# A change to a kernel

A Trainium2 kernel in raw Bass. Each change is traced through the code before it is run; then its result is given, and at the end why.

## The inputs

From the reference program:

~~~python
D_MODEL = 1024
BATCH = 1
SEQ = 256
DEPTH = 1
N_Q_HEADS = 16
N_KV_HEADS = 2
HEAD_DIM = 64
Q_PER_KV = N_Q_HEADS // N_KV_HEADS
WINDOW = 128
BLOCK = 128
ROPE_THETA = 500000.0
ROPE_DIM = HEAD_DIM // 4
ATTN_W = N_Q_HEADS * HEAD_DIM
KV_W = N_KV_HEADS * HEAD_DIM
CONV_CH = D_MODEL
CONV_WIDTH = 31
D_FF = 2816
PLE_DIM = 256
EPS = 1e-6
NEG_INF = -1e30
SPLIT_SIZES = (ATTN_W, KV_W, KV_W, 2 * CONV_CH, 2 * D_MODEL)
D_IN = sum(SPLIT_SIZES)
N_MOD = 9
GLA_HEADS = 4
GLA_DK = D_MODEL // 2
GLA_DV = D_MODEL
GLA_HK = GLA_DK // GLA_HEADS
GLA_HV = GLA_DV // GLA_HEADS
GLA_RANK = 16
GLA_TAU = 16.0
GLA_CHUNK = 64
FOX_HEADS = 16
FOX_HD = D_MODEL // FOX_HEADS
FOX_W = FOX_HEADS * FOX_HD
Q_BLOCK = 128
SPLITS = (GLA_DK, GLA_DK, GLA_DV, GLA_RANK, GLA_DV, FOX_W, FOX_W, FOX_W, FOX_HEADS, D_MODEL, D_MODEL)
IN_COLS = 2 * GLA_DK + 2 * GLA_DV + GLA_RANK + 3 * FOX_W + FOX_HEADS + 2 * D_MODEL
_drawn_inputs = setup_inputs
def setup_inputs(seed=0):
    out = dict(first_inputs(seed))
    for name, value in second_inputs(seed + 1).items():
        if name != "x":
            out[name + "_2"] = value
    return out
def setup_inputs(seed=0):
    import zlib
    import numpy as np
    out = dict(_drawn_inputs(seed))
    spreads = {}
    factors = {'mix_norm': 2.753,
     'q_norm': 8.0,
     'k_norm': 8.0,
     'sinks': 32.934,
     'dw_b': 4.133,
     'conv_ln_g': 3.019,
     'conv_ln_b': 8.0,
     'ffn2_norm': 3.12,
     'ple_gate_norm': 42.515,
     'g_post_2': 12.546,
     'b_a_2': 6.257,
     'b_f_2': 64.0,
     'g_gla_2': 29.6,
     'ple_norm': 6.191,
     'w_pb_2': 4.959}
    for name, (base, spread) in spreads.items():
        noise = np.random.default_rng([zlib.crc32(name.encode()), seed]).standard_normal(out[name].shape)
        drawn = base * np.exp(spread * noise) if base else spread * noise
        out[name] = __import__('jax').numpy.asarray(drawn.astype(out[name].dtype))
    for name, factor in factors.items():
        out[name] = (out[name] * factor).astype(out[name].dtype)
    return out
~~~

## The kernel

This version passes the check below. Parts that the changes do not touch are left out, as marked.

~~~python
from contextlib import ExitStack
import concourse.bass as bass
from concourse import mybir
F32 = mybir.dt.float32
F32R = mybir.dt.float32r
BF16 = mybir.dt.bfloat16
I32 = mybir.dt.int32
ALU = mybir.AluOpType
ACT = mybir.ActivationFunctionType
AX = mybir.AxisListType.X
P = 128
S = 256
T = S // P
D = 1024
# ... lines 15 to 20 left out
RING = 8
LEAD = 2
EPS = 1e-6
# ... lines 24 to 26 left out
HD = 64
GH = 4
GDK = 128
GDV = 256
# ... lines 31 to 62 left out
def two_blocks(nc, A, consts, out):
    ctx = ExitStack()
    with ctx:
# ... lines 66 to 75 left out
        def keep(name, shape, dt=F32):
            return place(name, shape, dt)[0]
        raw, RAW0, e = place("raw", [P, RING, UNIT])
        w_lo, _, _ = place("w_lo", [P, RING, UNIT], F32R, RAW0)
        w_hi = keep("w_hi", [P, RING, UNIT], F32R)
        x = keep("x", [P, T, D])
        a_hi = keep("a_hi", [P, KC, S], F32R)
        a_lo = keep("a_lo", [P, KC, S], F32R)
        b_hi, B0, _ = place("b_hi", [P, KC, S], F32R)
        b_lo = keep("b_lo", [P, KC, S], F32R)
        m_hi, _, _ = place("m_hi", [P, D], F32R, B0)
        m_lo, _, _ = place("m_lo", [P, D], F32R, B0 + 8192)
        GT, GT0, _ = place("GT", [P, 3, D])
        const = keep("const", [P, C_GLA])
        onesr = keep("onesr", [P, P], F32R)
        identb = keep("identb", [P, P], BF16)
        maskD = keep("maskD", [P, P], BF16)
        maskWD = keep("maskWD", [P, 2 * P], BF16)
        par = keep("par", [P, KC, NROW])
        csil = keep("csil", [P, KC])
        gain0 = keep("gain0", [P, KC])
        modA = keep("modA", [P, 3, KC])
        modB = keep("modB", [P, 3, KC])
        gq = keep("gq", [P, HD])
        gk = keep("gk", [P, HD])
        sinkb = keep("sinkb", [P, NH])
        bfb = keep("bfb", [P, NH])
        baT = keep("baT", [P, GH])
        wa2 = keep("wa2", [16, 512])
        ss = keep("ss", [P, 2])
        rstd = keep("rstd", [P, 2])
        pss = keep("pss", [P, 2])
        prs = keep("prs", [P, 2])
        rt = keep("rt", [P, 3, 36])
# ... lines 110 to 115 stand in the diff
        ARENA2 = at[0]
        ada = keep("ada", [P, 3, D])
        acc_m = keep("acc_m", [P, 2, D])
        brow = keep("brow", [1, D])
# ... lines 120 to 123 left out
        h, _, _ = place("h", [P, T, D], F32, HB)
# ... lines 125 to 127 left out
        prow, _, e = place("prow", [NROW, D], F32, ARENA)
# ... lines 129 to 133 left out
        qkv, Q0, e = place("qkv", [P, T, 1280], F32, e)
        gates, _, e = place("gates", [P, T, 2 * D], F32, e)
# ... lines 136 to 139 left out
        lnb, _, e = place("lnb", [P, 2, S], F32, e)
        lnt, _, _ = place("lnt", [P, 3, S], F32, B0)
        qsq, _, e = place("qsq", [P, T, 18, HD], F32, B0)
# ... lines 143 to 147 left out
        kdup, _, e = place("kdup", [P, T, 2, 2, HD], F32, e)
# ... lines 149 to 165 left out
        ga_ss, _, e = place("ga_ss", [P, 5, 8], F32, e)
# ... lines 167 to 171 left out
        ya, _, e = place("ya", [P, GH, S], F32, e)
        la, _, e = place("la", [P, GH, S], F32, e)
# ... lines 174 to 176 left out
        qd, _, e = place("qd", [P, GH * S], F32, e)
# ... lines 178 to 184 left out
        oat, _, e = place("oat", [P, T, D], F32, e)
        ps = ctx.enter_context(nc.psum_tensor("ps", [P, 8, 512], F32))
# ... lines 187 to 195 left out
        def sem(name):
            if name not in sems:
                sems[name] = ctx.enter_context(nc.semaphore(name))
            return sems[name]
        units = []
        MIX = [("conv", 0), ("conv", 1), ("qkv", 0), ("qkv", 1), ("qkv", 2), ("conv", 2), ("conv", 3)]
# ... lines 202 to 207 stand in the diff
            for i in range(0, KC, 2):
                if c1 is None:
# ... lines 210 to 213 left out
        def row_units(W):
            v = W.rearrange("(c p) n -> p c n", p=P)
            first = len(units)
            for i in range(W.shape[0] // P):
                units.append(([v[:, i:i + 1, :]], 1, D))
# ... lines 219 to 227 left out
        for kind, j in MIX:
            if kind == "conv":
                cols_units(w_in, CA + j * HALF, 512, CB + j * HALF)
            elif kind == "qkv":
# ... lines 232 to 252 left out
        count = [0] * RING
        need = []
        for u in range(NU):
            count[u % RING] += 16 * len(units[u][0])
            need.append(count[u % RING])
# ... lines 258 to 266 left out
        NORM = {"f0": 0, "mix": 1, "f1": 2, "gate": 3, "f2": 4, "mix2": 5, "f3": 6}
        TURN = {"f0": 0, "mix": 1, "att": 2, "merge": 3, "f1": 4, "gate": 5, "f2": 6, "mix2": 7, "oa": 8, "att2": 9, "merge2": 10, "f3": 11}
        ONE_ROW = ["dw_b", "conv_ln_g", "conv_ln_b", "mix_norm", "ffn2_norm", "ple_gate_norm", "c_2"]
        MADE = {"merge": 0, "f2": 1, "mix2": 2, "oa": 3, "merge2": 4, "f3": 5}
        FOLDED = ["f0", "mix", "f1", "gate"]
        SCALE_ROW = {"mix": ("mix_norm", 0), "f1": ("ffn2_norm", 0), "gate": ("ple_gate_norm", 0)}
        def gain(key, c):
            if key == "f0":
                return gain0[:, c:c + 1]
            r = ROW[SCALE_ROW[key]]
# ... lines 277 to 282 stand in the diff
        POOL_CH = [0, 4]
        VECT_CH = [2, 6]
# ... lines 285 to 306 left out
        def _(sp):
            def load_unit(u):
# ... lines 309 to 311 left out
                dst = raw[:, u % RING, 0:nk * n].rearrange("p (c n) -> p c n", c=nk)
                if len(src) == 1:
                    sp.dma_start(dst, src[0]).then_inc(landed[u % RING], 16)
                else:
                    sp.dma_start(dst[:, :, 0:n // 2], src[0]).then_inc(landed[u % RING], 16)
                    sp.dma_start(dst[:, :, n // 2:n], src[1]).then_inc(landed[u % RING], 16)
# ... lines 318 to 329 left out
        def _(pool):
            w_ada = A["w_ada_2"][0].rearrange("(c p) n -> c p n", p=P)
            def load_ada(i0, i1):
                for i in range(i0, i1):
# ... lines 334 to 336 left out
                    pool.dma_start(ada[:, i % 3, :], w_ada[k, :, m * D:(m + 1) * D]).then_inc(sem(f"ada_landed{i % 3}"), 16)
            def load_brow(g):
# ... lines 339 to 341 left out
                pool.dma_start(brow[:, :], A["b_ada_2"][0:1, m * D:(m + 1) * D]).then_inc(sem("brow_landed"), 16)
# ... lines 343 to 350 left out
            for dst, src in ((gq, "q_norm"), (gk, "k_norm"), (sinkb, "sinks"), (bfb, "b_f_2")):
                pool.dma_start(dst[:, :], A[src][0].partition_broadcast(P)).then_inc(sem("small_landed"), 16)
# ... lines 353 to 361 left out
            for g in range(2):
                c = POOL_CH[g]
                for k in range(1, TAPS):
# ... lines 365 to 368 left out
                    pool.tensor_tensor(y[:, c:c + 2, :], y[:, c:c + 2, :], prod[:, j % 2, :, :], ALU.add).then_inc(sem("pool_step"), 1)
# ... lines 370 to 380 left out
        def _(act):
            def hi_part(u):
                _, nk, n = units[u]
# ... lines 384 to 389 stand in the diff
                    if q == 0:
                        for i in range(XQ):
# ... lines 392 to 396 left out
                    act.activation(junk[:, t, :], x[:, t, :], ACT.Square, accum_out=ss[:, t:t + 1]).then_inc(sem("ss_ready"), 1)
            def turned_hi(key, hi=a_hi, units_between=False, cs=range(KC)):
                k = TURN[key]
                for c in cs:
# ... lines 401 to 405 left out
                    if key in FOLDED:
                        i = act.activation(hi[:, c, :], src, ACT.Copy, scale=gain(key, c))
                    elif key in MODS:
                        g = MODS[key]
                        i = act.activation(hi[:, c, :], src, ACT.Identity, scale=modA[:, g, c:c + 1], bias=modB[:, g, c:c + 1])
# ... lines 411 to 413 left out
            def post_squares(key, junk, end=None):
                for t in range(T):
                    if end is not None and t == 0:
                        act.wait_ge(sem("first_tile"), POST[key] + 1)
                    elif end is not None:
                        act.wait_ge(used, end)
                    act.activation(junk[:, t, :], wide(t), ACT.Square, accum_out=pss[:, t:t + 1]).then_inc(sem("pss_ready"), 1)
            def ffn_part(f):
                up, dn = ffn[f]
                for j in range(UPB):
                    w.to(up + 4 * j + 6)
                    if j == 0 and f < 2:
                        act.wait_ge(sem("rstd_ready"), NORM[FFN[f]] + 1)
                    if j == 0 and f == 0:
                        act.wait_ge(sem("par_ready"), 1)
                        act.activation(csil[:, :], par[:, :, ROW[("c_2", 0)]], ACT.Silu).then_inc(sem("csil_ready"), 1)
# ... lines 430 to 433 left out
                    for t in range(T):
                        if j >= 2:
                            act.wait_ge(sem("hid_ready"), f * UPB + j - 1)
                        act.activation(sg[:, j % 2, t, :], acc(t, j % 2)[:, 0:HALF], ACT.Silu,
# ... lines 438 to 443 stand in the diff
                    act.activation(m_hi[:, :], acc_m[:, (3 * f + 2) % 2, :], ACT.Copy).then_inc(sem("gate_hi"), 1)
                w.to(dn + FC + 3)
# ... lines 446 to 449 left out
            def weigh2(i):
# ... lines 451 to 458 left out
                for q in range(nh):
                    act.activation(pr2[:, i % 2, q * L:(q + 1) * L], ps[:, 4, q * L:(q + 1) * L], ACT.Exp, bias=s[:, 1, q:q + 1],
# ... lines 461 to 470 left out
            def products(n, limit=2 * TAP2):
                for i in range(made[0], min(made[0] + n, limit)):
# ... lines 473 to 480 left out
                    else:
# ... lines 482 to 484 left out
                        ins = act.activation(prod[:, j % 2, half, :], src, ACT.Copy, scale=par[:, c, k:k + 1])
                    ins.then_inc(sem("conv_product"), 1)
                made[0] = max(made[0], min(made[0] + n, limit))
            def weigh(i):
# ... lines 489 to 498 left out
                for q in range(nh):
                    act.activation(pr[:, i % 2, q * L:(q + 1) * L], ps[:, 4, q * L:(q + 1) * L], ACT.Exp, bias=s[:, 1, q:q + 1],
                                   scale=qs[:, n, h0 + q:h0 + q + 1], accum_out=s[:, 2, q:q + 1]).then_inc(sem("a1_exp"), 1)
                act.wait_ge(sem("a1_sink"), i + 1)
                act.activation(s[:, 3, 0:nh], s[:, 4, 0:nh], ACT.Exp).then_inc(sem("a1_exp"), 1)
# ... lines 504 to 514 left out
            turned_hi("f0", units_between=True)
            w.to(4)
            norm_squares("f0", h)
# ... lines 518 to 529 stand in the diff
                    act.activation(uT[:, 2 * j:2 * j + 2, TAPS - 1:], ps[:, 4 + j % 2, :].rearrange("p (c n) -> p c n", c=2),
                                   ACT.Copy).then_inc(sem("uT_ready"), 1)
                if A0 - 3 <= slot <= A0:
                    c = slot - A0 + 3
                    act.wait_ge(sem("q_turned"), c + 1)
                    act.activation(qT[:, 2 * c:2 * c + 2, :].rearrange("p c n -> p (c n)"), ps[:, Q_BANKS[c], :], ACT.Copy)\
                       .then_inc(sem("qT_ready"), 1)
                if 0 <= a < NG:
# ... lines 538 to 543 stand in the diff
                act.wait_ge(used, M1 + slot + 1)
                if p == 0:
                    act.wait_ge(sem("rstd_ready"), NORM["mix"] + 1)
                for t in range(T):
                    r = rstd[:, t:t + 1]
                    if kind == "conv":
                        if j >= 2:
                            act.wait_ge(sem("cub_ready"), j - 1)
                        act.activation(csg[:, j % 2, t, :], acc(t, p % 2)[:, HALF:], ACT.Sigmoid, scale=r).then_inc(sem("csg_ready"), 1)
                    elif kind == "qkv":
                        n = 512 if j < 2 else 256
                        act.activation(qkv[:, t, 512 * j:512 * j + n], acc(t, p % 2)[:, 0:n], ACT.Copy, scale=r).then_inc(sem("mix_evac"), 1)
                    else:
                        act.activation(gates[:, t, 512 * j:512 * j + 512], acc(t, p % 2), ACT.Copy, scale=r).then_inc(sem("mix_evac"), 1)
# ... lines 558 to 561 left out
                products(6)
            products(2 * TAP2)
            for half in range(2):
# ... lines 565 to 575 stand in the diff
                g, b = ROW[("conv_ln_g", 0)], ROW[("conv_ln_b", 0)]
                act.activation(cf[:, c, :], y[:, c, :], ACT.Silu, scale=par[:, c, g:g + 1], bias=par[:, c, b:b + 1]).then_inc(sem("cf_ready"), 1)
# ... lines 578 to 593 left out
            act.wait_ge(sem("rstd_ready"), NORM["gate"] + 1)
            w.to(u_pg + KC + 2)
            act.activation(st[:, 0, 0, 0:T], rstd[:, :], ACT.Sigmoid)
            w.to(u_pg + KC + 3)
            for t in range(T):
                if t == 0:
                    act.wait_ge(sem("first_tile"), 1)
# ... lines 601 to 613 stand in the diff
                    act.wait_ge(sem("alow_turned"), 1)
                    act.activation(alT[:, :], ps[0:16, 6, 0:S], ACT.Copy).then_inc(sem("alT_ready"), 1)
                    act.wait_ge(sem("nf_ready"), 1)
                    act.activation(lf[:, 1, :, :], lf[:, 1, :, :], ACT.Exp).then_inc(sem("act_step"), 1)
                    act.wait_ge(sem("act_step"), 1)
                    act.activation(lf[:, 1, :, :], lf[:, 1, :, :], ACT.Ln, bias=1.0).then_inc(sem("lnf_ready"), 1)
                if b in (2, 3):
                    act.wait_ge(sem("z_turned"), b - 1)
                    dst = (qa if b == 2 else ka)[:, :, :].rearrange("p h n -> p (h n)")
                    act.activation(dst, ps[:, 4:6, :].rearrange("p b n -> p (b n)"), ACT.Copy).then_inc(sem("qka_ready"), 1)
                if b == 3:
                    act.wait_ge(sem("na_ready"), 1)
                    act.activation(la[:, :, :], la[:, :, :], ACT.Exp).then_inc(sem("act_step"), 1)
                    act.wait_ge(sem("act_step"), 2)
                    act.activation(la[:, :, :], la[:, :, :], ACT.Ln, bias=1.0).then_inc(sem("lna_ready"), 1)
                if 8 <= b <= 11:
                    act.wait_ge(sem("z_turned"), b - 5)
                    dst = qb if b < 10 else kb
                    for i in range(2):
                        h0 = 8 * (b % 2) + 2 * i
                        act.activation(dst[:, h0:h0 + 2, :].rearrange("p h n -> p (h n)"), ps[0:AUG, 4 + i, :], ACT.Copy)\
                           .then_inc(sem("qkb_act"), 1)
            w.to(M2 + 4)
            for b in range(13):
                u1 = u_mix2[b + 1]
                if b >= 5:
                    w.to(u1 + 1)
                    act.wait_ge(sem("diff_ready"), b - 4)
                    act.activation(dd[:, :, :], dd[:, :, :], ACT.Exp, scale=1.0 / 16.0).then_inc(sem("decay_ready"), 1)
# ... lines 643 to 646 left out
                for t in range(T):
# ... lines 648 to 650 left out
                    elif b in (1, 2):
                        if b == 2:
                            act.wait_ge(sem("z_turned"), 1)
                        i = act.activation(zt[:, t, :], src, ACT.Copy, scale=GDK ** -0.5 if b == 1 else 1.0)
                    elif b in (3, 4):
                        i = act.activation(va[:, t, 512 * (b - 3):512 * (b - 2)], src, ACT.Copy)
                    elif b in (5, 6):
                        i = act.activation(ra[:, t, 512 * (b - 5):512 * (b - 4)], src, ACT.Silu)
                    elif b in (7, 8, 9, 10):
                        act.wait_ge(sem("z_turned"), b - 5)
                        i = act.activation(aug[:, t, :, 0:HD], src.rearrange("p (h d) -> p h d", d=HD), ACT.Copy,
                                           scale=HD ** -0.5 if b < 9 else 1.0)
# ... lines 663 to 673 stand in the diff
                for t in range(T):
                    act.activation(gates2[:, t, 512 * b:512 * b + 512], acc(t, b % 2), ACT.Copy).then_inc(sem("gates2_evac"), 1)
# ... lines 676 to 690 left out
            for half in range(2):
                for t in range(T):
# ... lines 693 to 707 stand in the diff
                _, nk, n = units[u]
                dve.wait_ge(hi_ready, u + 1)
# ... lines 710 to 713 left out
            def then(ins):
                steps[0] += 1
                ins.then_inc(sem("dve_step"), 1)
                dve.wait_ge(sem("dve_step"), steps[0])
            def rsqrt(dst, src, scale, tmp, signal=None, count=0):
                v, a = tmp[0], tmp[1]
                then(dve.tensor_scalar(v, src, scale, EPS, ALU.mult, ALU.add))
                then(dve.tensor_scalar(dst.bitcast(I32), v.bitcast(I32), -0.5, 1597463007.0, ALU.mult, ALU.add))
                for n in range(3):
                    then(dve.tensor_tensor(a, dst, dst, ALU.mult))
                    then(dve.scalar_tensor_tensor(a, a, -0.5, v, ALU.mult, ALU.mult))
                    i = dve.scalar_tensor_tensor(dst, a, 1.5, dst, ALU.add, ALU.mult)
                    if n == 2 and signal is not None:
                        i.then_inc(signal, 1)
# ... lines 728 to 733 stand in the diff
                row_scales(key)
                for n in range(2):
                    for t in range(T):
                        c = slice(512 * n, 512 * (n + 1))
                        dve.tensor_scalar(h[:, t, c], x[:, t, c], rstd[:, t:t + 1], None, ALU.mult).then_inc(sem("h_ready"), 1)
            def folded_norm(key):
                turned_lo(key)
                row_scales(key)
# ... lines 742 to 748 stand in the diff
                        c = slice(512 * n, 512 * (n + 1))
                        dve.scalar_tensor_tensor(x[:, t, c], acc(t, n), factor, x[:, t, c], ALU.mult, ALU.add).then_inc(sem("x_ready"), 1)
            def turned_lo(key, hi=a_hi, lo=a_lo, units_between=False, cs=range(KC)):
                k = TURN[key]
                for c in cs:
# ... lines 754 to 760 left out
                    elif key in MODS:
                        g = MODS[key]
                        then(dve.tensor_scalar(shifted(c), src, modA[:, g, c:c + 1], modB[:, g, c:c + 1], ALU.mult, ALU.add))
# ... lines 764 to 805 left out
            def hidden_lo(f, j):
                dve.wait_ge(sem("hid_hi_ready"), f * UPB + j + 1)
                dst, hf = (b[:, 2 * j:2 * j + 2, :].rearrange("p c n -> p (c n)") for b in (hid_lo, hid_hi))
                dve.tensor_tensor(dst, ps[:, 4 + j % 2, :], hf.bitcast(F32), ALU.subtract).then_inc(sem("hid_lo_ready"), 1)
            def ada_products(i0, n):
                for i in range(i0, i0 + n):
# ... lines 812 to 819 left out
                    else:
                        dve.wait_ge(sem("ada_used"), i)
                        ins = dve.scalar_tensor_tensor(acc_m[:, m % 2, :], ada[:, i % 3, :], csil[:, k:k + 1], acc_m[:, m % 2, :],
                                                       ALU.mult, ALU.add)
                    ins.then_inc(sem("ada_used"), 1)
                    if m % 3 == 2 and k == KC - 1:
# ... lines 826 to 828 left out
                        dve.tensor_tensor(acc_m[0:1, m % 2, :], acc_m[0:1, m % 2, :], brow[:, :], ALU.add).then_inc(sem("brow_used"), 1)
# ... lines 830 to 832 left out
            def take_mods(key, j):
                for m in MOD_AT.get((key, j), ()):
                    dve.wait_ge(sem("mod_summed"), m + 1)
                    g, kind = m // 3, m % 3
                    if kind == 0:
                        i = dve.tensor_tensor(modB[:, g, :], ps[:, 6, 0:KC], par[:, :, ROW[("b_ada_2", m)]], ALU.add)
                    elif kind == 1:
                        r = ROW[("g_pre_2", g)]
                        then(dve.tensor_tensor(modA[:, g, :], ps[:, 6, 0:KC], par[:, :, ROW[("b_ada_2", m)]], ALU.add))
                        i = dve.scalar_tensor_tensor(modA[:, g, :], modA[:, g, :], 1.0, par[:, :, r], ALU.add, ALU.mult)
# ... lines 843 to 848 left out
            def add_post(key):
                n = POST[key]
                g = GT[:, MODS[key], :]
# ... lines 852 to 858 stand in the diff
                dve.wait_ge(sem("post_made"), 2 * n)
                dve.tensor_tensor(x[:, 1, :], x[:, 1, :], h[:, 1, :], ALU.add).then_inc(sem("x_ready"), 2)
                dve.wait_ge(sem("x_ready"), x_count[key])
            x_count = {"f2": 20, "mix2": 24, "f3": 28}
            def heaviest2(i):
# ... lines 864 to 868 left out
                then(dve.tensor_reduce(s[:, 0, 0:nh], src, AX, ALU.max))
                dve.tensor_scalar(s[:, 1, 0:nh], s[:, 0, 0:nh], -1.0, None, ALU.mult).then_inc(sem("a2_bias"), 1)
            def take_values2(i):
# ... lines 872 to 874 left out
                then(dve.reciprocal(s[:, 5, 0:nh], s[:, 2, 0:nh]))
                dve.wait_ge(sem("a2_values"), i + 1)
                dst = oat[:, n, h0 * HD:(h0 + nh) * HD].rearrange("p (h d) -> p h d", d=HD)
                src = ps[:, 5, 0:nh * HD].rearrange("p (h d) -> p h d", d=HD)
                dve.tensor_tensor(dst, src, s[:, 5, 0:nh].unsqueeze(2).to_broadcast([P, nh, HD]), ALU.mult).then_inc(sem("a2_evict"), 1)
            def heaviest(i):
# ... lines 881 to 887 left out
                then(dve.tensor_reduce(s[:, 0, 0:nh], src, AX, ALU.max))
                then(dve.tensor_tensor(s[:, 0, 0:nh], s[:, 0, 0:nh], nqs[:, n, h0:h0 + nh], ALU.mult))
                dve.tensor_tensor(s[:, 1, 0:nh], s[:, 0, 0:nh], nsink[:, h0:h0 + nh], ALU.min).then_inc(sem("a1_bias"), 1)
                dve.wait_ge(sem("a1_bias"), i + 1)
                dve.tensor_tensor(s[:, 4, 0:nh], sinkb[:, h0:h0 + nh], s[:, 1, 0:nh], ALU.add).then_inc(sem("a1_sink"), 1)
            def take_values(i):
# ... lines 894 to 899 left out
                dst = qkv[:, n, h0 * HD:(h0 + nh) * HD].rearrange("p (h d) -> p h d", d=HD)
                src = ps[:, 5, 0:nh * HD].rearrange("p (h d) -> p h d", d=HD)
                dve.tensor_tensor(dst, src, s[:, 5, 0:nh].unsqueeze(2).to_broadcast([P, nh, HD]), ALU.mult).then_inc(sem("a1_evict"), 1)
            tapped = [0]
            def conv(n, limit=2 * TAP2):
                for i in range(tapped[0], min(tapped[0] + n, limit)):
# ... lines 906 to 913 left out
                    if k == 0:
                        r = ROW[("dw_b", 0)]
                        ins = dve.tensor_scalar(part, src, par[:, c, 0:1], par[:, c, r:r + 1], ALU.mult, ALU.add)
                    else:
                        dve.wait_ge(sem("conv_step"), i - 1)
                        ins = dve.scalar_tensor_tensor(y[:, c, :] if k == TAPS - 1 else part, src, par[:, c, k:k + 1], part, ALU.mult, ALU.add)
                    ins.then_inc(sem("conv_step"), 1)
                tapped[0] = max(tapped[0], min(tapped[0] + n, limit))
            def gate_product(buf, part, done, t):
                dve.tensor_tensor(buf[:, t, part * D:(part + 1) * D], wide(t), buf[:, t, part * D:(part + 1) * D], ALU.mult)\
                   .then_inc(sem(done), 1)
            def merge(buf, done):
                for n in range(2):
                    a, b = slice(512 * n, 512 * (n + 1)), slice(D + 512 * n, D + 512 * (n + 1))
                    for t in range(T):
                        dve.tensor_tensor(buf[:, t, b], behind(t)[:, a], buf[:, t, b], ALU.mult).then_inc(sem(done), 1)
                    for t in range(T):
                        dve.wait_ge(sem(done), 2 * n + t + 1)
                        dve.tensor_tensor(buf[:, t, a], buf[:, t, a], buf[:, t, b], ALU.add).then_inc(sem("h_ready"), 1)
            dve.wait_ge(sem("gain0_turned"), 1)
            dve.tensor_copy(gain0[:, :], ps[:, 1, 0:KC]).then_inc(sem("gain0_ready"), 1)
            dve.wait_ge(sem("gain0_ready"), 1)
# ... lines 936 to 941 stand in the diff
            dve.tensor_copy(maskD[:, :], const[:, C_D:C_D + P]).then_inc(sem("mask_ready"), 1)
            dve.tensor_copy(maskWD[:, 0:P], const[:, C_W:C_W + P]).then_inc(sem("mask_ready"), 1)
# ... lines 944 to 948 left out
            folded_norm("mix")
            dve.memset(uT[:, :, 0:TAPS - 1], 0.0).then_inc(sem("uT_ready"), 1)
# ... lines 951 to 964 stand in the diff
                    r = rs36[:, 18 * t:18 * t + NH]
                    dve.tensor_scalar(qs[:, t, :], r, HD ** -0.5, None, ALU.mult).then_inc(sem("qs_ready"), 1)
                    dve.tensor_scalar(nqs[:, t, :], r, -HD ** -0.5, None, ALU.mult).then_inc(sem("qs_ready"), 1)
                    kn = zt_[:, NH:, :]
                    then(dve.tensor_tensor(kn, kn, rs36[:, 18 * t + NH:18 * t + 18].unsqueeze(2).to_broadcast([P, 2, HD]), ALU.mult))
                    dve.tensor_tensor(zt_[:, 0:NH, :], zt_[:, 0:NH, :], gq[:, :].unsqueeze(1).to_broadcast([P, NH, HD]), ALU.mult)
                    then(dve.tensor_tensor(kn, kn, gk[:, :].unsqueeze(1).to_broadcast([P, 2, HD]), ALU.mult))
                elif part == 4:
# ... lines 973 to 978 left out
                    then(i)
                else:
                    for t in range(T):
                        dve.tensor_tensor(z[:, t, :, 0:8], rope[:, t, 0, :, :], rope[:, t, 1, :, :], ALU.subtract)
                        i = dve.tensor_tensor(z[:, t, :, 8:16], rope[:, t, 2, :, :], rope[:, t, 3, :, :], ALU.add)
                    then(i)
                    for t in range(T):
                        for g in range(2):
                            dve.tensor_copy(kdup[:, t, g, :, :], z[:, t, NH + g, :].unsqueeze(1).to_broadcast([P, 2, HD])).then_inc(sem("qk_ready"), 1)
                    dve.memset(kTz[:, :, :, :], 0.0).then_inc(sem("kTz_cleared"), 1)
            for slot in range(NMIX):
                p, i = slot // 4, slot % 4
                a = slot - A0
                if 0 <= a < NG:
                    heaviest(a)
                w.to(M1 + slot + 4)
                if 1 <= a <= NG:
                    take_values(a - 1)
                if Q1 <= slot < Q1 + 6:
                    shape_heads(slot - Q1)
                if i == 1:
                    take_mods("mix", p)
                if slot == A0 - 3:
                    dve.wait_ge(sem("k_turned"), 1)
                    dve.wait_ge(sem("kTz_cleared"), 1)
                    for g in range(2):
                        for half in range(2):
                            r = slice(half * HD, (half + 1) * HD)
                            dve.tensor_copy(kTz[r, g, half, :], ps[r, K_BANK, g * S:(g + 1) * S]).then_inc(sem("kT_ready"), 1)
                if slot > 10 and not Q1 <= slot < Q1 + 6:
                    conv(3 if slot < Q1 else 4, TAP2 if slot <= 30 else 2 * TAP2)
                if i == 3 and MIX[p][0] == "conv":
                    j = MIX[p][1]
                    for t in range(T):
# ... lines 1013 to 1015 left out
                        ins = dve.scalar_tensor_tensor(cub[:, j % 2, t, :], acc(t, p % 2)[:, 0:HALF], rstd[:, t:t + 1],
# ... lines 1017 to 1025 left out
            dve.wait_ge(sem("y_summed"), 1)
            then(dve.tensor_scalar(lnb[:, 0, :], ps[:, 6, 0:S], 1.0 / D, None, ALU.mult))
            for c in range(0, KC, 2):
                v = y[:, c:c + 2, :]
# ... lines 1030 to 1036 stand in the diff
            scaled(0)
            for c in range(0, KC, 2):
                if c + 2 < KC:
# ... lines 1040 to 1069 left out
            dve.wait_ge(sem("pss_ready"), 2)
            dve.wait_ge(sem("grow_landed"), 16)
            rsqrt(prs[:, :], pss[:, :], 1.0 / D, small(rt))
            for t in range(T):
                dve.scalar_tensor_tensor(emb[:, t, :], wide(t), prs[:, t:t + 1], grow[:, :], ALU.mult, ALU.mult).then_inc(sem("emb_ready"), 1)
            w.to(u_pg + KC + 3)
            dve.wait_ge(sem("emb_ready"), T)
            for t in range(T):
                dve.wait_ge(sem("gate_ready"), t + 1)
                then(dve.tensor_tensor(h[:, t, :], h[:, t, :], emb[:, t, :], ALU.mult))
                dve.tensor_tensor(x[:, t, :], x[:, t, :], h[:, t, :], ALU.add).then_inc(sem("x_ready"), 2)
# ... lines 1081 to 1090 left out
            def masked(i):
# ... lines 1092 to 1096 left out
                tmp = gtmp[:, :].rearrange("p (h n) -> p h n", n=P)
                for tile in range(T):
                    src = ps[:, 4 + tile, :].rearrange("p (h n) -> p h n", n=P)
                    if i == 0:
                        ins = dve.tensor_tensor(AT[:, tile, :, :], src, m, ALU.mult)
                    else:
                        then(dve.tensor_tensor(tmp, src, m, ALU.mult))
                        ins = dve.tensor_tensor(AT[:, tile, :, :], AT[:, tile, :, :], tmp, ALU.add)
# ... lines 1105 to 1126 left out
            for b in range(13):
# ... lines 1128 to 1136 left out
                if b == 2:
# ... lines 1138 to 1140 left out
                    for q in range(GH):
                        i = dve.tensor_scalar(ya[:, q, :], ps[:, 6 + q // 2, (q % 2) * S:(q % 2 + 1) * S], baT[:, q:q + 1], None, ALU.add)
                    then(i)
# ... lines 1144 to 1147 left out
                if b == 4:
                    dve.wait_ge(sem("lna_ready"), 1)
                    then(dve.scalar_tensor_tensor(la[:, :, :], ya[:, :, :], 0.0, la[:, :, :], ALU.min, ALU.subtract))
                    for q in range(GH):
                        dve.tensor_tensor_scan(bc[:, q, :], ones[:, 0:1].to_broadcast([P, S]), la[:, q, :], 0.0, ALU.mult, ALU.add)\
                           .then_inc(sem("bc_ready"), 1)
                    dve.wait_ge(sem("bc_ready"), GH)
# ... lines 1155 to 1157 left out
                    then(dve.memset(qd[:, :], 0.0))
                    then(dve.memset(kd[:, :], 0.0))
                if 8 <= b <= 11:
                    dve.wait_ge(sem("z_turned"), b - 5)
                    dst = qb if b < 10 else kb
                    for i in range(2, 4):
                        h0 = 8 * (b % 2) + 2 * i
                        dve.tensor_copy(dst[:, h0:h0 + 2, :].rearrange("p h n -> p (h n)"), ps[0:AUG, 4 + i, :]).then_inc(sem("qkb_dve"), 1)
# ... lines 1166 to 1168 left out
                if 7 <= b <= 10:
# ... lines 1170 to 1173 left out
                    one, col, sign = (HD, HD + 1, 1.0) if b < 9 else (HD + 1, HD, -1.0)
                    dve.memset(aug[:, :, :, one], 1.0).then_inc(sem("aug_ready"), 1)
# ... lines 1176 to 1182 stand in the diff
                    i = dve.scalar_tensor_tensor(va[:, t, c], ps[:, 4 + 2 * t + q // 2, (q % 2) * GDV:(q % 2 + 1) * GDV],
                                                 ga_ss[:, 1, t * GH + q:t * GH + q + 1], ggla[:, c], ALU.mult, ALU.mult)
# ... lines 1185 to 1212 left out
            add_post("mix2")
            w.to(u_wo2 + KC + 4)
            normalise("f3")
# ... lines 1216 to 1219 left out
        def _(pe):
            def slot(u, buf, kk, n, c0=0, c1=None):
# ... lines 1222 to 1249 left out
            def turn(key, src, pieces=range(4)):
                for b in pieces:
# ... lines 1252 to 1257 left out
                    if key in FOLDED and key != "f0" and b % 2 == 0:
                        pe.wait_ge(sem("x_ready"), 4 * (NORM[key] - 1) + b + 2)
# ... lines 1260 to 1428 left out
            def evacuated(p):
# ... lines 1430 to 1432 left out
                else:
                    pe.wait_ge(sem("mix_evac"), 2 * (j + 1) if kind == "qkv" else 6 + 2 * (j + 1))
# ... lines 1435 to 1487 left out
            i.then_inc(sem("y_summed"), 1)
# ... lines 1489 to 1492 left out
            i.then_inc(sem("y_summed"), 1)
# ... lines 1494 to 1591 left out
            for t in range(T):
                for q in range(GH):
                    dst = ps[:, 4 + 2 * t + q // 2, (q % 2) * GDV:(q % 2 + 1) * GDV]
# ... lines 1595 to 1659 left out
~~~

## The check

Each version is built for the chip and then run in the instruction-level simulator with its race detector on. The run must end, and the outputs must be finite and agree with the reference within bounds. A version can fail by a data race, a semaphore race, a deadlock, NaN or inf, wrong values, a read of memory that it has not written, or a refusal by the build. The simulator fills memory that was never written with NaN and refuses most reads of bytes that still belong to an earlier tile. The race detector takes semaphore waits and drains, with what follows from them, as order. Queue order serves between TensorE's matmuls and transposes, except in the row-tile case below; on another engine it does not order a compute instruction's write after an earlier compute instruction's read, whatever the distance. It also counts as data races, when nothing orders them, two engines on one PSUM bank and 32-partition quadrant, reads included; two matmuls from different row tiles of one tiling mode into one bank and quadrant; and two Pool instructions in which different Q7 cores both read or both write the same 16 partitions, the cores being counted from each operand's start partition. A wait on an engine's compute instruction covers its earlier compute instructions. Most reads of SBUF or PSUM bytes last written under another tensor's name are refused, padding included.

## Change 1, to the kernel above

~~~diff
--- before.py
+++ after.py
@@ -110,6 +110,7 @@
         rs36 = keep("rs36", [P, 36])
         st = keep("st", [P, 4, 6, 4])
         nsink = keep("nsink", [P, NH])
+        epsb = keep("epsb", [P, 2])
         kd, KD0, _ = place("kd", [P, GH * S])
         b_lo_f, _, _ = place("b_lo_f", [P, 2 * S], F32, KD0)
         prod, _, _ = place("prod", [P, 2, 2, S], F32, KD0)
@@ -202,6 +203,7 @@
         MIX += [("gate", i) for i in range(4)]
         MIX_AT = {b: p for p, b in enumerate(MIX)}
         NMIX = 4 * len(MIX)
+        Q1 = 4 * MIX_AT[("qkv", 2)] + 4
         def cols_units(W, c0, n, c1=None):
             v = W.rearrange("(c p) n -> p c n", p=P)
             first = len(units)
@@ -277,6 +279,7 @@
             return par[:, c, r:r + 1]
         MODS = {"f2": 0, "mix2": 1, "f3": 2}
         FFN = ["f0", "f1", "f2", "f3"]
+        ROOTS = ["heads", "ln", "f2", "f2_post", "mix2", "gla", "mix2_post", "f3", "f3_post"]
         XQ = 4
         XW = D // XQ
         POST = {"emb": 0, "f2": 1, "mix2": 2, "f3": 3}
@@ -384,6 +387,20 @@
                 act.wait_ge(landed[u % RING], need[u])
                 act.activation(w_hi[:, u % RING, 0:nk * n], raw[:, u % RING, 0:nk * n], ACT.Copy).then_inc(hi_ready, 1)
             w = Stream(hi_part)
+            tables = [0]
+            def load_table(f):
+                if tables[0] >= 1:
+                    act.wait_ge(sem("table_used"), tables[0])
+                tables[0] += 1
+                act.activation(epsb[:, 1:2], epsb[:, 0:1], f).then_inc(sem("table_used"), 1)
+            def square_root(key, dst, src, scale):
+                act.activation(dst, src, ACT.Sqrt, scale=scale, bias=epsb[:, 0:1]).then_inc(sem("sqrt_ready"), 1)
+            def norm_root(key):
+                act.wait_ge(sem("ss_ready"), 2 * NORM[key] + 2)
+                square_root(key, rt[:, 1, 0:2], ss[:, :], 1.0 / D)
+            def post_root(key):
+                act.wait_ge(sem("pss_ready"), 2 * POST[key] + 2)
+                square_root(key + "_post", rt[:, 1, 0:2], pss[:, :], 1.0 / D)
             def norm_squares(key, junk):
                 q = NORM[key]
                 for t in range(T):
@@ -438,6 +455,8 @@
                                        scale=rstd[:, t:t + 1] if f < 2 else 1.0).then_inc(sem("silu_ready"), 1)
                 w.to(dn + 5)
                 hidden_hi(f, UPB - 1)
+                if f >= 2:
+                    load_table(ACT.Sqrt)
                 w.to(dn + 7)
                 if f < 3:
                     act.wait_ge(sem("brow_used"), f + 1)
@@ -518,12 +537,15 @@
             ffn_part(0)
             w.to(ffn[0][1] + FC + 4)
             folded_norm("mix")
+            act.wait_ge(sem("eps_ready"), 1)
             for slot in range(NMIX):
                 p, i = slot // 4, slot % 4
                 a = slot - A0
                 if 1 <= a <= NG:
                     take_turned(a - 1)
                 w.to(M1 + slot + 4)
+                if slot == Q1:
+                    load_table(ACT.Sqrt)
                 if i == 2 and p >= 1 and MIX[p - 1][0] == "conv":
                     j = MIX[p - 1][1]
                     act.wait_ge(sem("conv_turned"), j + 1)
@@ -538,6 +560,10 @@
                     weigh(a)
                 if slot >= 7:
                     products(3, TAP2 if slot < 27 else 2 * TAP2)
+                if slot == Q1:
+                    act.wait_ge(sem("heads_summed"), 1)
+                    square_root("heads", rt[:, 1, :], rt[:, 2, :], 1.0 / HD)
+                    load_table(ACT.Sigmoid)
                 if i < 3:
                     continue
                 kind, j = MIX[p]
@@ -565,11 +591,15 @@
                 for t in range(T):
                     v = gates[:, t, D * half:D * half + D]
                     act.activation(v, v, ACT.Sigmoid).then_inc(sem("gates_ready"), 1)
+            load_table(ACT.Sqrt)
             w.to(u_ap + KC + 3)
             for c in range(0, KC, 2):
                 act.wait_ge(sem("yc_ready"), c // 2 + 1)
                 act.activation(ysq[:, c:c + 2, :], y[:, c:c + 2, :], ACT.Square).then_inc(sem("ysq_ready"), 1)
             w.to(u_cp + 2)
+            act.wait_ge(sem("var_ready"), 1)
+            act.activation(lnt[:, 1, :], lnt[:, 0, :], ACT.Sqrt).then_inc(sem("sqrt_ready"), 1)
+            load_table(ACT.Silu)
             for c in range(KC):
                 if c % 2 == 0:
                     act.wait_ge(sem("yn_ready"), c // 2 + 1)
@@ -601,13 +631,18 @@
                 else:
                     act.wait_ge(used, u_pg + KC)
                 act.activation(h[:, t, :], behind(t), ACT.Sigmoid, scale=rstd[:, t:t + 1]).then_inc(sem("gate_ready"), 1)
+            load_table(ACT.Sqrt)
             w.to(u_pg + KC + 4)
             norm_squares("f2", h)
+            norm_root("f2")
             turned_hi("f2")
+            load_table(ACT.Silu)
             ffn_part(2)
             post_squares("f2", h, ffn[2][1] + FC)
+            post_root("f2")
             w.to(ffn[2][1] + FC + 4)
             norm_squares("mix2", h)
+            norm_root("mix2")
             turned_hi("mix2")
             def between(b):
                 if b == 1:
@@ -663,11 +698,15 @@
                     else:
                         i = act.activation(vb[:, t, 512 * (b - 11):512 * (b - 10)], src, ACT.Copy)
                     i.then_inc(sem("mix2_evac"), 1)
+            load_table(ACT.Sqrt)
             for t in range(T):
                 act.wait_ge(sem("gla_out"), t + 1)
                 for q in range(GH):
                     act.activation((qd, kd)[t][:, q * GDV:(q + 1) * GDV], ps[:, 4 + 2 * t + q // 2, (q % 2) * GDV:(q % 2 + 1) * GDV],
                                    ACT.Square, accum_out=ga_ss[:, 0, t * GH + q:t * GH + q + 1]).then_inc(sem("gla_squares"), 1)
+            act.wait_ge(sem("gla_squares"), T * GH)
+            square_root("gla", ga_ss[:, 3, :], ga_ss[:, 0, :], 1.0 / GDV)
+            load_table(ACT.Exp)
             G = u_mix2[13]
             def evict_gates2(b):
                 act.wait_ge(used, G + 4 * b + 4)
@@ -693,15 +732,20 @@
                     v = gates2[:, t, D * half:D * half + D]
                     act.activation(v, v, ACT.Sigmoid).then_inc(sem("gates2_ready"), 1)
                     w.to(u_pa + 7 + 2 * half + t)
+            load_table(ACT.Sqrt)
             w.to(u_wo2 + 4)
             turned_hi("merge2")
             w.to(u_wo2 + KC + 3)
             post_squares("mix2", h, u_wo2 + KC)
+            post_root("mix2")
             w.to(u_wo2 + KC + 4)
             norm_squares("f3", h)
+            norm_root("f3")
             turned_hi("f3")
+            load_table(ACT.Silu)
             ffn_part(3)
             post_squares("f3", h, ffn[3][1] + FC)
+            post_root("f3")
         @block.vector
         def _(dve):
             def lo_part(u):
@@ -728,6 +772,24 @@
                         dve.wait_ge(signal, count)
                     else:
                         then(i)
+            def inverse_root(key, dst, src, scale, tmp, signal=None, count=0):
+                v, a = tmp[0], tmp[1]
+                i = dve.tensor_scalar(v, src, scale, EPS, ALU.mult, ALU.add)
+                if key == "ln":
+                    i.then_inc(sem("var_ready"), 1)
+                    dve.wait_ge(sem("var_ready"), 1)
+                else:
+                    then(i)
+                dve.wait_ge(sem("sqrt_ready"), ROOTS.index(key) + 1)
+                then(dve.reciprocal(dst, a))
+                then(dve.tensor_tensor(a, dst, dst, ALU.mult))
+                then(dve.scalar_tensor_tensor(a, a, -0.5, v, ALU.mult, ALU.mult))
+                i = dve.scalar_tensor_tensor(dst, a, 1.5, dst, ALU.add, ALU.mult)
+                if signal is not None:
+                    i.then_inc(signal, 1)
+                    dve.wait_ge(signal, count)
+                else:
+                    then(i)
             def small(r, n=2):
                 return [rt[:, 0, 0:n], rt[:, 1, 0:n]]
             def normalise(key):
@@ -742,7 +804,10 @@
             def row_scales(key):
                 q = NORM[key]
                 dve.wait_ge(sem("ss_ready"), 2 * q + 2)
-                rsqrt(rstd[:, :], ss[:, :], 1.0 / D, small(rt), sem("rstd_ready"), q + 1)
+                if key in MODS:
+                    inverse_root(key, rstd[:, :], ss[:, :], 1.0 / D, small(rt), sem("rstd_ready"), q + 1)
+                else:
+                    rsqrt(rstd[:, :], ss[:, :], 1.0 / D, small(rt), sem("rstd_ready"), q + 1)
             def add_to_x(key, factor):
                 for n in range(2):
                     for t in range(T):
@@ -852,7 +917,7 @@
                 dve.wait_ge(sem("pss_ready"), 2 * n + 1)
                 dve.tensor_tensor(h[:, 0, :], wide(0), g, ALU.mult).then_inc(sem("post_made"), 1)
                 dve.wait_ge(sem("pss_ready"), 2 * n + 2)
-                rsqrt(prs[:, :], pss[:, :], 1.0 / D, small(rt))
+                inverse_root(key + "_post", prs[:, :], pss[:, :], 1.0 / D, small(rt))
                 dve.wait_ge(sem("post_made"), 2 * n - 1)
                 dve.scalar_tensor_tensor(x[:, 0, :], h[:, 0, :], prs[:, 0:1], x[:, 0, :], ALU.mult, ALU.add).then_inc(sem("x_ready"), 2)
                 dve.scalar_tensor_tensor(h[:, 1, :], wide(1), prs[:, 1:2], g, ALU.mult, ALU.mult).then_inc(sem("post_made"), 1)
@@ -936,6 +1001,7 @@
             turned_lo("f0", units_between=True)
             w.to(4)
             row_scales("f0")
+            dve.memset(epsb[:, 0:1], EPS).then_inc(sem("eps_ready"), 1)
             dve.wait_ge(sem("const_landed"), 16)
             dve.tensor_copy(onesr[:, :], ones).then_inc(sem("onesr_ready"), 1)
             dve.tensor_copy(identb[:, :], ident).then_inc(sem("mask_ready"), 1)
@@ -951,14 +1017,15 @@
             dve.wait_ge(sem("small_landed"), 96)
             dve.tensor_scalar(nsink[:, :], sinkb[:, :], -1.0, None, ALU.mult).then_inc(sem("nsink_ready"), 1)
             z = qkv[:, :, 0:18 * HD].rearrange("p t (h d) -> p t h d", d=HD)
-            Q1 = 4 * MIX_AT[("qkv", 2)] + 4
             def shape_heads(part):
                 if part == 0:
                     dve.wait_ge(sem("mix_evac"), 6)
                     then(dve.tensor_tensor(qsq[:, :, :, :], z, z, ALU.mult))
-                    then(dve.tensor_reduce(rt[:, 2, :].rearrange("p (t h) -> p t h", t=T), qsq[:, :, :, :], AX, ALU.add))
+                    dve.tensor_reduce(rt[:, 2, :].rearrange("p (t h) -> p t h", t=T), qsq[:, :, :, :], AX, ALU.add)\
+                       .then_inc(sem("heads_summed"), 1)
+                    dve.wait_ge(sem("heads_summed"), 1)
                 elif part == 1:
-                    rsqrt(rs36[:, :], rt[:, 2, :], 1.0 / HD, small(rt, 36))
+                    inverse_root("heads", rs36[:, :], rt[:, 2, :], 1.0 / HD, small(rt, 36))
                 elif part in (2, 3):
                     t = part - 2
                     zt_ = z[:, t, :, :]
@@ -1030,7 +1097,7 @@
                 dve.tensor_tensor(v, v, lnb[:, 0, :].unsqueeze(1).to_broadcast([P, 2, S]), ALU.subtract).then_inc(sem("yc_ready"), 1)
             dve.wait_ge(sem("yc_ready"), KC // 2)
             dve.wait_ge(sem("y_summed"), 2)
-            rsqrt(lnb[:, 1, :], ps[:, 5, 0:S], 1.0 / D, [lnt[:, 0, :], lnt[:, 1, :]])
+            inverse_root("ln", lnb[:, 1, :], ps[:, 5, 0:S], 1.0 / D, [lnt[:, 0, :], lnt[:, 1, :]])
             def scaled(c):
                 v = y[:, c:c + 2, :]
                 dve.tensor_tensor(v, v, lnb[:, 1, :].unsqueeze(1).to_broadcast([P, 2, S]), ALU.mult).then_inc(sem("yn_ready"), 1)
@@ -1176,7 +1243,7 @@
                     dve.tensor_scalar(aug[:, :, :, col], f, sign, None, ALU.mult).then_inc(sem("aug_ready"), 1)
             masked(NSTEP - 1)
             dve.wait_ge(sem("gla_squares"), T * GH)
-            rsqrt(ga_ss[:, 1, :], ga_ss[:, 0, :], 1.0 / GDV, [ga_ss[:, 2, :], ga_ss[:, 3, :]])
+            inverse_root("gla", ga_ss[:, 1, :], ga_ss[:, 0, :], 1.0 / GDV, [ga_ss[:, 2, :], ga_ss[:, 3, :]])
             for t in range(T):
                 for q in range(GH):
                     c = slice(q * GDV, (q + 1) * GDV)
~~~

### Trace

**Step 1. The hunks in order.**
- New buffer `epsb` [P, 2] fp32, 8 bytes a partition.
- `Q1` moves to the top level; the list `ROOTS` has nine keys.
- ACT helpers: `load_table` (reads `epsb[:, 0:1]`, writes `epsb[:, 1:2]`, semaphore `table_used`), `square_root`, `norm_root`, `post_root` (write `rt[:, 1, 0:2]`, increment `sqrt_ready`).
- `ffn_part`: a dummy Sqrt for f >= 2.
- ACT mix loop: wait on `eps_ready`; at slot Q1 a dummy Sqrt, a wait on `heads_summed`, the root of `rt[:, 2, :]` into `rt[:, 1, :]`, a dummy Sigmoid.
- ACT layer norm: wait on `var_ready`, root of `lnt[:, 0, :]` into `lnt[:, 1, :]`.
- ACT roots for f2, f2_post, mix2, gla (`ga_ss[:, 3, :]`), mix2_post, f3, f3_post, with dummy loads.
- DVE `inverse_root`: reciprocal of ACT's root plus one Newton step.
- DVE: `row_scales`, `add_post`, heads, ln and gla call it; memset of `epsb[:, 0:1]`; the head reduce increments `heads_summed` in place of `dve_step`.

**Step 2. `epsb` and `table_used`.** Is `epsb[:, 0:1]` written before its first read? `dve.memset(epsb[:, 0:1], EPS).then_inc(sem("eps_ready"), 1)` follows `row_scales("f0")`. ACT runs `act.wait_ge(sem("eps_ready"), 1)` before the mix loop. The loads in `ffn_part` need f >= 2, so the first `load_table` is at slot Q1, behind that wait. Column 1 is only written. Load n waits for `table_used >= n - 1`, which only loads 1 to n - 1 can have raised, so each write follows the previous one. The memset needs nothing from ACT's mix loop, so no cycle forms.

**Step 3. The count of `sqrt_ready`.** ACT increments in this order: heads (1), ln (2), `norm_root("f2")` (3), `post_root("f2")` (4), `norm_root("mix2")` (5), gla (6), `post_root("mix2")` (7), `norm_root("f3")` (8), `post_root("f3")` (9). `ROOTS.index(key) + 1` gives the same nine values. MODS holds f2, mix2 and f3, so `row_scales` uses the new path only for those. The rsqrt for `emb` stays and touches no new semaphore. One engine increments, and the values agree.

**Step 4. Slot Q1, possible deadlock.** MIX is conv0, conv1, qkv0, qkv1, qkv2, so `("qkv", 2)` sits at p = 4 and Q1 = 20. DVE part 0 at slot 20 waits `mix_evac >= 6`; ACT gives increments 5 and 6 at slot 19 (i = 3, j = 2), before its own slot 20. Before `shape_heads(0)`, DVE runs `w.to(M1 + 24)`, whose `lo_part` waits on `hi_ready`. ACT runs its `w.to(M1 + slot + 4)` at the top of slot 20, ahead of the `heads_summed` wait. Attention cannot be running at slot 20. `kT_ready` comes at slot A0 - 3 and needs `k_turned`, which by its name follows `qk_ready` from part 5 at slot 25; the PE lines and A0 are left out. DVE's earlier `conv(3, ...)` calls need ACT's `uT` copies from earlier slots. ACT also places `products(3, ...)` of slot 20 before the new wait. In the other direction, DVE waits for `sqrt_ready >= 1` at slot 21, after its slot 20 increment of `heads_summed`. DVE skips `conv` on slots 20 to 25, but the products ACT issues at slot 20 existed in that position before, and any wait inside them is in left-out lines. No printed wait closes a cycle.

**Step 5. Slot Q1, the bytes of `rt`.** Does ACT's write of `rt[:, 1, :]` overtake an earlier DVE use? The last use is the rsqrt of `folded_norm("mix")`, which ends with `dve.wait_ge(signal, count)`. The reduce that increments `heads_summed` follows it on DVE, and a wait on it covers the earlier DVE instructions. ACT's read of `rt[:, 2, :]` is covered by the same wait. DVE writes `v = rt[:, 0, 0:36]`, which ACT does not touch. DVE reads `a` after `sqrt_ready >= 1`, and overwrites `a` after `then(dve.reciprocal(dst, a))`. Each access has its edge.

**Step 6. Layer norm.** DVE writes `lnt[:, 0, :]` from `ps[:, 5, 0:S]` and increments `var_ready`; EPS is already inside, so the Sqrt has no bias. ACT never reads bank 5 here, so no PSUM pair arises. `lnt` aliases `b_hi`, `m_hi` and `qsq` at B0. ACT's write of `lnt[:, 1, :]` waits on `var_ready`, a DVE instruction standing where the old rsqrt began, so it inherits the order DVE's own write had. Can it deadlock? `y_summed >= 2` needs `ysq_ready`, issued by ACT before the new wait. ACT runs `w.to(u_cp + 2)` before that wait too. DVE's stream position there is left out; since `yn_ready` was ACT's next wait in the old code and came after the rsqrt, the new wait asks for nothing later than that.

**Step 7. `norm_root` and `post_root` write `rt[:, 1, 0:2]`.** ACT waits only on its own semaphores, so the question is whether each write follows DVE's last use of that scratch.
- f2 (NORM 4, `ss_ready >= 10`): the last use is the `emb` rsqrt. It precedes the `x_ready` increments (+2 each) on DVE. `norm_squares` reads `x` and must wait on `x_ready`; those lines are left out.
- f2_post (POST 1, `pss_ready >= 4`): the last use is `inverse_root("f2")`, which precedes `h_ready`. `turned_hi("f2")` and the PE waits in `post_squares` follow from it.
- mix2, f3: `inverse_root(key + "_post")` precedes the `x_ready` increments in `add_post`.
- mix2_post, f3_post: the same chain as f2_post.

The accumulator outputs `ss` and `pss` are read on ACT only after a semaphore wait. The Trainium skill, VectorE: DVE Perf Modes, reports stale reads of a ScalarE accumulator output without one, and the waits remove that hazard. Reads of `ss` and `pss` by ACT end before `sqrt_ready`, which DVE waits on ahead of everything that releases the next squares.

**Step 8. gla.** With T * GH = 8, ACT waits `gla_squares >= 8`, reads `ga_ss[:, 0, :]` and writes `ga_ss[:, 3, :]`, the `a` of DVE. Old bytes under an aliased name are not read. The write follows `gla_out`, and lies in the same small tensor as the row 0 writes just before it. DVE's preceding `masked(NSTEP - 1)` feeds the PE work behind `gla_out`, not the Sqrt, so the waits run one way.

**Step 9. Legality and values.** Sqrt with an SBUF [P, 1] bias is the form the Trainium skill, ScalarE: Activation LUTs, describes; it warns against `Rsqrt` and `Reciprocal` on ACT, and neither is used. It also warns that sqrt has a loose budget of 65536 ULP, about 0.8 % at worst, with 58 ULP measured on [1, 2). One Newton step leaves about 1.5 e², near 1e-4 at the budget and negligible at the measured error. Every argument is a mean of squares plus EPS, so it is positive; ln sums `ysq` of the centred `y`. The dummy loads evaluate 1e-6 and stay finite. The range of Sqrt for large sums is not stated. Space grows by 8 bytes plus padding; the total cannot be formed.

**Step 10. Weighing.** No printed line yields a certain fault. The riskiest new access is ACT's write of `rt[:, 1, 0:2]` in `norm_root`, ordered only through the `x_ready` chain behind `act.wait_ge(sem("ss_ready"), 2 * NORM[key] + 2)`. Next comes a hang at `heads_summed`, where `w.to(M1 + slot + 4)` before the wait frees DVE. A race or hang in left-out lines remains possible. The forecast is a pass.

Verdict before the run: it passes the check (chance of passing: 76 in 100).

### Result

The version passed the check. It also gave the right result on a Trainium2 chip.

## Why change 1 passed

A near version failed with a data race:

~~~text
PsumBankConflict: PSUM bank conflict (core 0): Activation READ(ps) and the earlier DVE READ(ps) both use PSUM bank 5, partitions 0-31, and nothing orders them: the earlier instruction is DVE instruction #506 and engine Activation is only synchronized with DVE instructions through #505.
[cut]
~~~

From that version to this one:

~~~diff
--- before.py
+++ after.py
@@ -598,6 +598,6 @@
                 act.activation(ysq[:, c:c + 2, :], y[:, c:c + 2, :], ACT.Square).then_inc(sem("ysq_ready"), 1)
             w.to(u_cp + 2)
-            act.wait_ge(sem("y_summed"), 2)
-            square_root("ln", lnt[:, 1, :], ps[:, 5, 0:S], 1.0 / D)
+            act.wait_ge(sem("var_ready"), 1)
+            act.activation(lnt[:, 1, :], lnt[:, 0, :], ACT.Sqrt).then_inc(sem("sqrt_ready"), 1)
             load_table(ACT.Silu)
             for c in range(KC):
@@ -775,5 +775,10 @@
             def inverse_root(key, dst, src, scale, tmp, signal=None, count=0):
                 v, a = tmp[0], tmp[1]
-                then(dve.tensor_scalar(v, src, scale, EPS, ALU.mult, ALU.add))
+                i = dve.tensor_scalar(v, src, scale, EPS, ALU.mult, ALU.add)
+                if key == "ln":
+                    i.then_inc(sem("var_ready"), 1)
+                    dve.wait_ge(sem("var_ready"), 1)
+                else:
+                    then(i)
                 dve.wait_ge(sem("sqrt_ready"), ROOTS.index(key) + 1)
                 then(dve.reciprocal(dst, a))
~~~

The weakest place is the layer-norm root, the only one of the nine whose source lies in PSUM; the other eight read `ss`, `pss`, `rt` or `ga_ss` in SBUF.

The near version ran `square_root("ln", lnt[:, 1, :], ps[:, 5, 0:S], 1.0 / D)` on ACT behind `act.wait_ge(sem("y_summed"), 2)`. DVE's `tensor_scalar(v, src, scale, EPS, ...)` reads the same `ps[:, 5, 0:S]` behind the same count. Both reads wait on TensorE and neither read waits for the other; ACT's earlier waits on `yc_ready` cover only DVE work before this read. The message names an Activation read and an earlier DVE read, #506, on bank 5, partitions 0-31, with ACT synchronized only through #505. That DVE read is likely this `tensor_scalar`.

The rule comes from the check and agrees with the Trainium skill, PSUM — Partial Sum Buffer: two engines on one bank and quadrant collide even when both only read, and colliding readers get wrong data.

In this version only DVE reads bank 5 there, as in the passing kernel's `rsqrt`. It writes the variance plus EPS to `lnt[:, 0, :]` and increments `var_ready`. ACT runs `act.wait_ge(sem("var_ready"), 1)` and takes Sqrt of the SBUF copy. That wait orders the read of `lnt[:, 0, :]`, and it also places ACT's write of `lnt[:, 1, :]` after earlier DVE work.

The trace in hindsight. Step 6 decided it: "ACT never reads bank 5 here, so no PSUM pair arises", with `var_ready` as the edge. The counts hold: nine `sqrt_ready` increments, Q1 = 20, `ss_ready >= 10`, `pss_ready >= 4`, T * GH = 8.

Step 4 rested on left-out lines (A0, the PE waits, the waits in `products`). Step 6's stream position, step 7's `x_ready` wait in `norm_squares` and step 8's chain to `gla_out` did too. The simulator pass settles the hang and `rt` race doubts for the check. The chip run settles the Sqrt range and accuracy for these inputs.

To carry over. When part of a computation moves from DVE to ACT, check whether its source is in PSUM: two engines released by the same TensorE semaphore are not ordered with each other, and two reads of one bank and quadrant conflict. Look for one reader of the bank and a semaphore from that reader to the other engine.
